# A change to a kernel

A Trainium2 kernel in raw Bass. Each change is traced through the code before it is run; then its result is given, and at the end why.

## The inputs

From the reference program:

~~~python
D_MODEL = 1024
BATCH = 1
SEQ = 512
DEPTH = 1
N_BRANCH = 4
BRANCH_W = 512
SSD_D_INNER = 512
SSD_HEAD_DIM = 64
SSD_HEADS = SSD_D_INNER // SSD_HEAD_DIM
SSD_GROUPS = 2
SSD_HPG = SSD_HEADS // SSD_GROUPS
SSD_STATE = 64
SSD_CONV = 4
SSD_CHUNK = 128
SSD_CONV_CH = SSD_D_INNER + 2 * SSD_GROUPS * SSD_STATE
DIL_PAIRS = ((128, 1), (512, 4), (2048, 16))
DIL_HPG = 4
DIL_HEAD_DIM = 128
DIL_HEADS = DIL_HPG * len(DIL_PAIRS)
DIL_BLOCK = 128
DIFF_HEADS = 4
DIFF_HEAD_DIM = 64
DIFF_QBLOCK = 128
HG_HEADS = 8
HG_KEY_DIM = 64
HG_VAL_DIM = BRANCH_W // HG_HEADS
HG_CHUNK = 64
N_EXPERTS = 64
N_EXPERT_GROUPS = 8
EXPERTS_PER_GROUP = N_EXPERTS // N_EXPERT_GROUPS
TOP_K = 2
D_EXPERT = 256
MOE_BLOCK = 128
NORM_EPS = 1e-6
MASK_VALUE = -1e30
IN_OFFSETS = tuple(sum(IN_WIDTHS[:i + 1]) for i in range(len(IN_WIDTHS) - 1))
D_IN = sum(IN_WIDTHS)
kernel_name = "hybrid_gated_ssd_dilated_diff_hgrn2_moe"
~~~

The reference program's inputs, by name, type and shape:

~~~text
x: float32 [1, 512, 1024]
c: float32 [1, 1024]
w_ada: float32 [1, 1024, 6144]
b_ada: float32 [1, 6144]
norm_mix_w: float32 [1, 1024]
norm_ffn_w: float32 [1, 1024]
w_in: float32 [1, 1024, 13576]
conv_w: float32 [1, 4, 768]
conv_b: float32 [1, 768]
ssd_dt_bias: float32 [1, 8]
ssd_a_log: float32 [1, 8]
ssd_d: float32 [1, 8]
ssd_norm_w: float32 [1, 512]
diff_lambda: float32 [1, 4, 64]
diff_subln_w: float32 [1, 128]
hgrn_lb_logits: float32 [1, 512]
hgrn_norm_w: float32 [1, 64]
w_merge: float32 [1, 4, 512, 1024]
w_out: float32 [1, 1024, 1024]
w_router: float32 [1024, 64]
router_bias: float32 [64]
w_expert_gate: float32 [1, 64, 1024, 256]
w_expert_up: float32 [1, 64, 1024, 256]
w_expert_down: float32 [1, 64, 256, 1024]
final_norm_w: float32 [1024]
~~~

## The kernel

This version passes the check below. Parts that the changes do not touch are left out, as marked.

~~~python
from contextlib import ExitStack
import concourse.bass as bass
from concourse import mybir
F32 = mybir.dt.float32
U32 = mybir.dt.uint32
ALU = mybir.AluOpType
ACT = mybir.ActivationFunctionType
AX_X = mybir.AxisListType.X
P = 128
T = 512
NT = T // P
D = 1024
KD = D // P
BW = 512
KB = BW // P
EPS = 1e-6
NEG = -1e30
SSD_H, SSD_P = 8, 64
CONV_CH, CONV_K = 768, 4
DIL_H, DIL_D = 4, 128
DIL_BLOCKS = 15
DIFF_H = 4
HG_H = 8
LEVELS = [1, 2, 4, 8, 16, 32, 64]
LAM_INIT = 0.8 - 0.6
N_EXP, GROUPS, F_EXP = 64, 8, 256
BLK = 96
MAX_BLOCKS = N_EXP + (2 * T - N_EXP) // BLK
E_SLOTS = 4
N_BLK = -(-MAX_BLOCKS // E_SLOTS) * E_SLOTS
MIN_BLOCKS = -(-2 * T // BLK)
AHEAD = 4
LIST_BLK = N_BLK + AHEAD
C_Z, C_XBC, C_DT = 0, 512, 1280
C_QB, C_KB, C_VB = 1288, 2824, 4360
C_QC, C_KC, C_VC = 5896, 6408, 6920
C_QD, C_FD, C_ID, C_GD = 7432, 7944, 8456, 8968
C_GATE = 9480
R_BADA, R_NMIX, R_NFFN, R_FIN, R_CONVB, R_CONVW, R_SSDN, R_SUBLN, R_HGN, R_LB = 0, 48, 56, 64, 72, 78, 102, 106, 107, 108
N_ROWS = 112
B_DTB, B_ALOG, B_DSK, B_LAM, B_RB = 0, 8, 16, 24, 280
N_BC = 344
ARENA = 27136
PLACES = {"open": (0, 11264), "merge": (0, 5120), "ssd": (0, 11264), "ssd_more": (17408, ARENA), "diff": (11264, 22528),
          "hg_in": (5120, 11264), "hg": (11264, ARENA), "dil": (5120, ARENA), "late": (5120, ARENA)}
class Order:
    def __init__(self, eng, own):
        self.eng, self.own, self.count = eng, own, {}
    def __call__(self, ins, sem=None):
        sem = self.own if sem is None else sem
        ins.then_inc(sem, 1)
        self.count[sem.name] = self.count.get(sem.name, 0) + 1
        self.eng.wait_ge(sem, self.count[sem.name])
    def free(self, ins, sem=None):
        sem = self.own if sem is None else sem
        ins.then_inc(sem, 1)
        self.count[sem.name] = self.count.get(sem.name, 0) + 1
def tokens_of(view, g, a):
    return view[:, P * a:P * a + P] if g == 0 else view.rearrange("p (i r) -> p r i", r=4)[:, a, :]
def build(nc, x, c, w_ada, b_ada, norm_mix_w, norm_ffn_w, w_in, conv_w, conv_b, ssd_dt_bias, ssd_a_log,
          ssd_d, ssd_norm_w, diff_lambda, diff_subln_w, hgrn_lb_logits, hgrn_norm_w, w_merge, w_out,
          w_router, router_bias, w_expert_gate, w_expert_up, w_expert_down, final_norm_w,
          h2_dram, y_dram, stat_dram, weight_dram, out):
    x_dram = x.rearrange("a (i p) d -> p (a i) d", p=P)
    out_dram = out.rearrange("a (i p) d -> p (a i) d", p=P)
    ada_dram = w_ada[0].rearrange("(p k) n -> p k n", p=P)
    in_dram = w_in[0].rearrange("(k p) n -> p k n", p=P)
    with ExitStack() as ctx:
        def sb(name, shape, dt=F32):
            return ctx.enter_context(nc.sbuf_tensor(name, shape, dt))
        def sem(name):
            return ctx.enter_context(nc.semaphore(name))
        proj_ps = [ctx.enter_context(nc.psum_tensor(f"proj_ps{i}", [P, 512], F32)) for i in range(2)]
        bank = [ctx.enter_context(nc.psum_tensor(f"bank{i}", [P, 512], F32)) for i in range(6)]
        ident = sb("ident", [P, P])
        ones = sb("ones", [P, P])
        upper = sb("upper", [P, P])
        upper_strict = sb("upper_strict", [P, P])
        causal = sb("causal", [P, P])
        band_prev = sb("band_prev", [P, P])
        apart = sb("apart", [P, P], U32)
        causal_4th = sb("causal_4th", [P, P])
        level_mask = sb("level_mask", [P, len(LEVELS), P])
        two_heads = sb("two_heads", [P, P])
        iota_exp = sb("iota_exp", [P, N_EXP])
        iota_grp = sb("iota_grp", [P, GROUPS])
        iota_blk = sb("iota_blk", [P, LIST_BLK])
        iota_row = sb("iota_row", [P, BLK])
        entry = sb("entry", [P, 2, 2, NT])
        rows = sb("rows", [N_ROWS, P])
        cols = sb("cols", [P, N_ROWS])
        bc_row = sb("bc_row", [1, N_BC])
        bc = sb("bc", [P, N_BC])
        mod = sb("mod", [P, 48])
        c_raw = sb("c_raw", [P, KD])
        c_act = sb("c_act", [P, KD])
        scale_mix = sb("scale_mix", [P, KD])
        ada_acc = [sb(f"ada_acc{i}", [P, 512]) for i in range(2)]
        scale_ffn = sb("scale_ffn", [P, KD])
        hT = sb("hT", [P, KD, T])
        branchT = sb("branchT", [P, 4 * KB, T])
        w_ring = [sb(f"w_ring{i}", [P, KD * 512]) for i in range(2)]
        small = sb("small", [P, 1024])
        arena = sb("arena", [P, ARENA])
        taken = {who: at for who, (at, _) in PLACES.items()}
        def place(who, n):
            at = taken[who]
            taken[who] = at + n
            assert taken[who] <= PLACES[who][1], (who, taken[who])
            return arena[:, at:at + n]
        w_slot = [w[:].rearrange("p (k n) -> p k n", k=KD) for w in w_ring]
        dve_order, act_order, pool_order = sem("dve_order"), sem("act_order"), sem("pool_order")
        consts_ready, apart_ready = sem("consts_ready"), sem("apart_ready")
        x_loaded, vec_loaded = sem("x_loaded"), sem("vec_loaded")
        w_loaded = [sem(f"w_loaded{i}") for i in range(2)]
        w_used, ada_done, ada_summed = sem("w_used"), sem("ada_done"), sem("ada_summed")
        ada_loaded = [sem(f"ada_loaded{i}") for i in range(2)]
        cols_turned, bc_spread = sem("cols_turned"), sem("bc_spread")
        c_ready = sem("c_ready")
        mod_copied = sem("mod_copied")
        xn_ready = sem("xn_ready")
        x_turned, h_ready = sem("x_turned"), sem("h_ready")
        proj_done, proj_out = sem("proj_done"), sem("proj_out")
        ssd_conv, ssd_act = sem("ssd_conv"), sem("ssd_act")
        ssd_turned, ssd_tok = sem("ssd_turned"), sem("ssd_tok")
        dt_abs, dt_exp, dt_arg, dt_ln = sem("dt_abs"), sem("dt_exp"), sem("dt_arg"), sem("dt_ln")
        adt_ready, acs_done, acs_ready = sem("adt_ready"), sem("acs_done"), sem("acs_ready")
        acs_exp = sem("acs_exp")
        ssd_score, ssd_diff, ssd_decay, ssd_m = sem("ssd_score"), sem("ssd_diff"), sem("ssd_decay"), sem("ssd_m")
        ssd_y, ssd_state, ssd_gated, squared = sem("ssd_y"), sem("ssd_state"), sem("ssd_gated"), sem("squared")
        z_act, var_ready, std_ready = sem("z_act"), sem("var_ready"), sem("std_ready")
        ssd_o, ssd_oT, ssd_out = sem("ssd_o"), sem("ssd_oT"), sem("ssd_out")
        ADA_FIRST, ADA = 4, 12
        x_tok = place("open", NT * D).rearrange("p (i d) -> p i d", i=NT)
        x_nrm = place("open", NT * D).rearrange("p (i d) -> p i d", i=NT)
        junk = place("open", D)
        ada_slot = [w_slot[0], w_slot[1]] + [branchT[:].rearrange("p c t -> p (c t)")[:, KD * 512 * i:KD * 512 * (i + 1)]
                                             .rearrange("p (k n) -> p k n", k=KD) for i in range(2)]
        ada_first = [place("open", 512) for _ in range(ADA_FIRST)]
        at = [0]
        def sm(n):
            at[0] += n
            assert at[0] <= 1024
            return small[:, at[0] - n:at[0]]
        x_sq, x_var, x_std, x_rstd = sm(NT), sm(NT), sm(NT), sm(NT)
        def over(ap, n):
            return ap.unsqueeze(1).to_broadcast([ap.shape[0], n, ap.shape[1]])
        def along(ap, n):
            return ap.unsqueeze(2).to_broadcast([ap.shape[0], ap.shape[1], n])
        PROJ = [("z", C_Z, 512, 4), ("xbc_a", C_XBC, 512, 4), ("xbc_b", C_XBC + 512, 264, 3),
# ... lines 151 to 154 left out
        N_BEFORE = len(PROJ)
        for g in range(3):
            PROJ += [(f"q_b{g}", C_QB + 512 * g, 512, 4), (f"k_b{g}", C_KB + 512 * g, 512, 4),
                     (f"v_b{g}", C_VB + 512 * g, 512, 4)]
        first_out = {name: sum(o for _, _, _, o in PROJ[:i]) for i, (name, _, _, _) in enumerate(PROJ)}
        outs_of = {name: o for name, _, _, o in PROJ}
        MERGE_ORDER = [0, 2, 3, 1]
        MERGE_UNITS = 4 * KD // 2
        UNITS = ["ada0", "ada1"] + [p[0] for p in PROJ[:N_BEFORE]]
        UNITS.remove(f"ada{ADA - 1}")
        UNITS += [f"merge{u}" for u in range(MERGE_UNITS // 2)] + [p[0] for p in PROJ[N_BEFORE:]]
        UNITS += [f"merge{u}" for u in range(MERGE_UNITS // 2, MERGE_UNITS)] + ["out0", "out1"]
        unit_of = {name: n for n, name in enumerate(UNITS)}
        def in_slot(name):
            n = unit_of[name]
            return 16 * sum(2 if u.startswith("merge") else 1 for u in UNITS[n % 2:n + 1:2])
        def out_ready(name):
            return first_out[name] + outs_of[name]
        def outputs(*names):
            return [(name, m) for name in names for m in range(outs_of[name])]
        merges = [("merge", t) for t in range(4 * KD)]
        work = outputs(*(p[0] for p in PROJ[3:N_BEFORE]))
        FILL = {"ssd": [work[a:b] for a, b in ((0, 4), (4, 6), (6, 8), (8, 10), (10, 12), (12, 14), (14, 16), (16, 18), (18, 19), (19, 20))],
# ... lines 178 to 180 left out
        def drained(points):
            taken_out, under_way = [], []
            for items in points:
                under_way = under_way + items
                taken_out.append(under_way[:-1])
                under_way = under_way[-1:]
            return taken_out + [under_way]
        DRAIN = {who: drained(points) for who, points in FILL.items()}
# ... lines 189 to 204 left out
        def hg_tiles(who="hg"):
            return place(who, NT * T).rearrange("p (n t) -> p n t", n=NT)
# ... lines 207 to 219 left out
        hg_sig, hg_f, hg_ln, hg_scan = sem("hg_sig"), sem("hg_f"), sem("hg_ln"), sem("hg_scan")
# ... lines 221 to 251 left out
        DIL_SCORES = []
# ... lines 253 to 302 left out
        UP_BANK = (bank[4], proj_ps[1])
# ... lines 304 to 325 left out
        TOKEN_MAJOR = {"z": 0, "v_c": 0, "i_d": 0, "g_d": 0, "v_b0": 0, "v_b1": 1, "v_b2": 2}
        tiles4 = lambda ap: [ap[:, n, :] for n in range(NT)]
        DEST = {"z": tiles4(z_tok), "xbc_a": [xbc_raw[:, i, 3:3 + T] for i in range(4)],
# ... lines 329 to 331 left out
        for g in range(3):
            DEST.update({f"q_b{g}": tiles4(dl_q), f"k_b{g}": tiles4(dl_k), f"v_b{g}": tiles4(dl_v[g])})
        for u in range(ADA_FIRST, ADA):
            DEST[f"ada{u}"] = [mod[:, 4 * u:4 * u + 4]]
        BRANCH_DONE = {0: ssd_out, KD: df_out, 2 * KD: hg_out, 3 * KD: dl_out}
        OUT_ORDER = [(0, 0), (1, 0), (0, 1), (1, 1), (2, 0), (2, 1), (3, 0), (3, 1)]
# ... lines 338 to 342 left out
        def _(sp):
            def load_vec(row, src, n):
                sp.dma_start(rows[row:row + n, :], src).then_inc(vec_loaded, 16)
# ... lines 346 to 348 left out
            load_vec(R_BADA, b_ada.rearrange("a (j q) -> (a j) q", q=P), 48)
            load_vec(R_NMIX, norm_mix_w.rearrange("a (j q) -> (a j) q", q=P), KD)
            load_vec(R_NFFN, norm_ffn_w.rearrange("a (j q) -> (a j) q", q=P), KD)
            load_vec(R_FIN, final_norm_w.rearrange("(j q) -> j q", q=P), KD)
            load_vec(R_CONVB, conv_b.rearrange("a (j q) -> (a j) q", q=P), 6)
            load_vec(R_CONVW, conv_w.rearrange("a k (j q) -> (a k j) q", q=P), 24)
            load_vec(R_SSDN, ssd_norm_w.rearrange("a (j q) -> (a j) q", q=P), KB)
            load_vec(R_SUBLN, diff_subln_w, 1)
            for half in range(2):
                sp.dma_start(rows[R_HGN:R_HGN + 1, 64 * half:64 * half + 64], hgrn_norm_w).then_inc(vec_loaded, 16)
            load_vec(R_LB, hgrn_lb_logits.rearrange("a (j q) -> (a j) q", q=P), KB)
            for at_, src in ((B_DTB, ssd_dt_bias), (B_ALOG, ssd_a_log), (B_DSK, ssd_d),
                             (B_LAM, diff_lambda.rearrange("a i n -> a (i n)")),
                             (B_RB, router_bias.rearrange("(a n) -> a n", a=1))):
                n = src.shape[1]
                sp.dma_start(bc_row[:, at_:at_ + n], src).then_inc(vec_loaded, 16)
            for u in range(ADA_FIRST):
                sp.dma_start(ada_slot[u], ada_dram[:, :, 512 * u:512 * u + 512]).then_inc(w_loaded[u] if u < 2 else ada_loaded[u - 2], 16)
            def slot_free(n):
                before = UNITS[n - 2]
                if n - 2 < 2:
                    sp.wait_ge(w_used, n - 1)
                elif before.startswith("ada"):
                    sp.wait_ge(ada_summed, int(before[3:]) - ADA_FIRST + 1)
                elif before.startswith("merge"):
                    sp.wait_ge(merge_done, 2 * int(before[5:]) + 2)
                else:
                    sp.wait_ge(proj_done, out_ready(before))
            columns = {name: (c0, width) for name, c0, width, _ in PROJ}
            for n, name in enumerate(UNITS[2:], 2):
                if name == "f_d":
                    sp.wait_ge(ssd_out, NT)
                    sp.dma_start(last_ada, ada_dram[:, :, 512 * (ADA - 1):512 * ADA]).then_inc(ada_loaded[0], 16)
                if name == f"merge{3 * MERGE_UNITS // 4 + 2}":
                    sp.wait_ge(dl_out, NT)
                    sp.dma_start(x2, x_dram).then_inc(x2_loaded, 16)
                slot_free(n)
                if name.startswith("merge"):
                    u = int(name[5:])
                    b, c0 = MERGE_ORDER[u // 4], 256 * (u % 4)
                    sp.dma_start(g_slot[n % 2], in_dram[:, :, C_GATE + b * D + c0:C_GATE + b * D + c0 + 256]).then_inc(w_loaded[n % 2], 16)
                    sp.dma_start(m_slot[n % 2], w_merge[0][b].rearrange("(k p) n -> p k n", p=P)[:, :, c0:c0 + 256]).then_inc(w_loaded[n % 2], 16)
                elif name.startswith("out"):
                    c0 = 512 * int(name[3:])
                    sp.dma_start(w_slot[n % 2], w_out[0].rearrange("(k p) n -> p k n", p=P)[:, :, c0:c0 + 512]).then_inc(w_loaded[n % 2], 16)
                elif name.startswith("ada"):
                    c0 = 512 * int(name[3:])
                    sp.dma_start(w_slot[n % 2], ada_dram[:, :, c0:c0 + 512]).then_inc(w_loaded[n % 2], 16)
                else:
                    c0, width = columns[name]
                    sp.dma_start(w_slot[n % 2][:, :, 0:width], in_dram[:, :, c0:c0 + width]).then_inc(w_loaded[n % 2], 16)
            sp.dma_start(m_ring[0].rearrange("p k n -> p (k n)")[:, 0:KD * N_EXP].rearrange("p (k e) -> p k e", k=KD),
                         w_router.rearrange("(k p) e -> p k e", p=P)).then_inc(router_loaded, 16)
# ... lines 402 to 409 left out
            def expert_weights(b, s, first):
                e = sp.value_load(blk_exp[0:1, bass.ds(b, 1)], min_val=0, max_val=N_EXP - 1)
                if not first:
                    sp.wait_ge(gu_done, 2 * b - 2 * (E_SLOTS - 1))
                for half, w in enumerate((w_expert_gate, w_expert_up)):
                    sp.dma_start(w_wide[s][:, half],
                                 w[0][bass.ds(e, 1)].rearrange("a (p k) f -> (a p) k f", k=KD)).then_inc(e_loaded[s], 16)
                if not first:
                    sp.wait_ge(down_done, b - (E_SLOTS - 1))
                sp.dma_start(w_down[s], w_expert_down[0][bass.ds(e, 1)].rearrange("a (p j) d -> (a p) j d", j=2))\
                  .then_inc(down_loaded[s], 16)
# ... lines 421 to 437 left out
        def _(pool):
# ... lines 439 to 476 left out
            for i in range(ADA - ADA_FIRST):
                name, acc = f"ada{ADA_FIRST + i}", ada_acc[i % 2]
                if name in unit_of:
                    w = w_slot[unit_of[name] % 2]
                    pool.wait_ge(w_loaded[unit_of[name] % 2], in_slot(name))
                else:
                    w = last_ada
                    pool.wait_ge(ada_loaded[0], 32)
                if i == 0:
                    pool.wait_ge(c_ready, 1)
                if i >= 2:
                    pool.wait_ge(proj_done, out_ready(f"ada{ADA_FIRST + i - 2}"))
                p(pool.tensor_tensor(w, w, along(c_act[:], 512), ALU.mult))
                p(pool.tensor_tensor(w[:, 0:4, :], w[:, 0:4, :], w[:, 4:8, :], ALU.add))
                p(pool.tensor_tensor(w[:, 0:2, :], w[:, 0:2, :], w[:, 2:4, :], ALU.add))
                p(pool.tensor_tensor(acc[:], w[:, 0, :], w[:, 1, :], ALU.add), ada_summed)
            pool.wait_ge(df_out, NT)
            pool.memset(hg_attn, 0.0).then_inc(hg_zeroed, 1)
# ... lines 495 to 510 left out
            def gather(b, s, n):
                pool.tensor_copy(blk_tok[s][:], blk_list[:, bass.ds(b, 1)]).then_inc(ids_ready, 1)
                pool.wait_ge(ids_ready, n + 1)
                pool.sem_inc(passed)
                pool.indirect_dma_start(out=xg[s][0:BLK, :], out_offset=None, in_=h2_dram,
                                        in_offset=bass.IndirectOffsetOnAxis(ap=blk_tok[s][:], axis=0)).then_inc(xg_loaded[s], 16)
            def scatter(b, s, n):
                pool.wait_ge(y_ready, 2 * b + 2)
                pool.tensor_copy(blk_dst[s][:], blk_list[:, bass.ds(b + LIST_BLK, 1)]).then_inc(ids_ready, 1)
                pool.wait_ge(ids_ready, n + 1)
                pool.sem_inc(passed)
                pool.indirect_dma_start(out=y_dram, out_offset=bass.IndirectOffsetOnAxis(ap=blk_dst[s][:], axis=0),
                                        in_=yb[s][0:BLK, :], in_offset=None, bounds_check=2 * T - 1, oob_is_err=False)\
                    .then_inc(y_stored[s], 16)
# ... lines 525 to 532 left out
                    b = AHEAD * it + s
                    with pool.If(b < n_valid):
                        pool.wait_ge(xg_turned, b + 1)
                        gather(b + AHEAD, s, 2 * b + AHEAD)
                        scatter(b, s % 2, 2 * b + AHEAD + 1)
        @block.tensor
        def _(pe):
            pe.wait_ge(consts_ready, 5)
            pe.wait_ge(vec_loaded, 16 * 17)
            pe.transpose(bank[2][:, 0:N_ROWS], rows[:], ident[0:N_ROWS, 0:N_ROWS]).then_inc(cols_turned, 1)
            pe.matmul(bank[3][:, 0:N_BC], ones[0:1, :], bc_row[:], start=True, stop=True).then_inc(bc_spread, 1)
            def sum_partitions(ps, c0, acc):
                for j in range(4):
                    mm = pe.matmul(ps[:, c0 + j:c0 + j + 1], acc[:, P * j:P * j + P], ones[:, 0:1], start=True, stop=True)
                return mm
            for u in range(ADA_FIRST):
                pe.wait_ge(w_used, u + 1)
                sum_partitions(bank[4], 4 * u, ada_first[u]).then_inc(ada_done, 1)
            pe.wait_ge(xn_ready, NT)
            for k in range(KD):
                if k >= 2:
                    pe.wait_ge(h_ready, k - 1)
                for i in range(NT):
                    mm = pe.transpose(bank[k % 2][:, P * i:P * i + P], x_nrm[:, i, P * k:P * k + P], ident[:])
                mm.then_inc(x_turned, 1)
            pe.wait_ge(h_ready, KD)
            def at_unit(name):
                n = unit_of[name]
                pe.wait_ge(w_loaded[n % 2], in_slot(name))
                return n % 2
            def project(name, m):
                o = first_out[name] + m
                ps = proj_ps[o % 2]
                if not name.startswith("ada"):
                    w = w_slot[unit_of[name] % 2]
                if name.startswith("ada"):
                    pe.wait_ge(ada_summed, int(name[3:]) - ADA_FIRST + 1)
                elif m == 0:
                    at_unit(name)
                if o >= 2:
                    pe.wait_ge(proj_out, o - 1)
                if name.startswith("ada"):
                    mm = sum_partitions(ps, 0, ada_acc[int(name[3:]) % 2])
                elif (name, m) == ("xbc_b", 2):
                    for a in range(NT):
                        for k in range(KD):
                            mm = pe.matmul(ps[:, 8 * a:8 * a + 8], hT[:, k, P * a:P * a + P], w[:, k, 256:264],
                                           start=(k == 0), stop=(k == KD - 1))
                elif name in TOKEN_MAJOR:
                    for k in range(KD):
                        mm = pe.matmul(ps[:], tokens_of(hT[:, k, :], TOKEN_MAJOR[name], m), w[:, k, :], start=(k == 0), stop=(k == KD - 1))
                else:
                    for k in range(KD):
                        mm = pe.matmul(ps[:], w[:, k, P * m:P * m + P], hT[:, k, :], start=(k == 0), stop=(k == KD - 1))
                mm.then_inc(proj_done, 1)
            def merge(t):
# ... lines 589 to 595 left out
                if t:
                    pe.wait_ge(gate_out, t)
                c0 = P * (t % 2)
                for k in range(KD):
                    mm = pe.matmul(proj_ps[0][:], g_slot[slot][:, k, c0:c0 + P], hT[:, k, :], start=(k == 0), stop=(k == KD - 1))
                mm.then_inc(gate_done, 1)
                if t:
                    pe.wait_ge(merge_mul, t)
                for k in range(KB):
                    mm = pe.matmul(proj_ps[1][:], m_slot[slot][:, k, c0:c0 + P], branchT[:, b * KB + k, :], start=(k == 0), stop=(k == KB - 1))
                mm.then_inc(merge_done, 1)
            def emit(items):
                for name, m in items:
                    if name == "merge":
                        merge(m)
                    else:
                        project(name, m)
# ... lines 613 to 615 left out
            for i in range(NT):
                if i >= 2:
                    pe.wait_ge(ssd_tok, i - 1)
                for t in range(4):
                    mm = pe.transpose(bank[i % 2][:, P * t:P * t + P], xbcT[:, t, P * i:P * i + P], ident[:])
                mm.then_inc(ssd_turned, 1)
            for i in range(NT):
                mm = pe.transpose(bank[2][:, P * i:P * i + P], xbcT[:, 4, P * i:P * i + P], ident[:])
            mm.then_inc(ssd_turned, 1)
            pe.wait_ge(adt_ready, 1)
# ... lines 626 to 660 left out
            DF_STEPS = [(i, h) for i in range(NT) for h in range(DIFF_H)]
            pe.wait_ge(proj_out, out_ready("v_c"))
            pe.wait_ge(ssd_out, NT)
            def df_scores(n):
                i, h = DF_STEPS[n]
                if n >= 2:
                    pe.wait_ge(df_masked, 2 * n - 2)
                for m in range(2):
                    s = slice(64 * m, 64 * m + 64)
                    mm = pe.matmul(bank[2 * (n % 2) + m][:, 0:P * (i + 1)], df_q[s, h, P * i:P * i + P],
                                   df_k[s, h, 0:P * (i + 1)], start=True, stop=True)
                mm.then_inc(df_score, 1)
# ... lines 673 to 722 left out
            for i in range(NT):
# ... lines 724 to 743 left out
                for j in range(KB):
                    mm = pe.transpose(bank[2][:, P * j:P * j + P], hg_o[:, P * j:P * j + P], ident[:])
                mm.then_inc(hg_oT, 1)
            for g in range(3):
# ... lines 748 to 752 left out
                if g == 0:
                    pe.wait_ge(hg_out, NT)
                for n, (gg, j, _, tiles, prev) in enumerate(DIL_SCORES):
                    if gg != g:
                        continue
                    if n >= 4:
                        pe.wait_ge(dl_masked, n - 3)
                    for c_, a in enumerate(tiles):
                        mm = pe.matmul(bank[n % 4][:, P * c_:P * c_ + P], tokens_of(dl_q[:, j, :], g, a),
                                       tokens_of(dl_k[:, j, :], g, a - 1 if prev else a), start=True, stop=True)
                    mm.then_inc(dl_score, 1)
            emit(FILL["dil"][0])
            for j in range(DIL_H):
# ... lines 766 to 768 left out
                for b in range(DIL_BLOCKS):
                    mm = pe.transpose(bank[b // 4][:, P * (b % 4):P * (b % 4) + P], dl_p[:, j, b, :], ident[:])
                    if b % 4 == 3 or b == DIL_BLOCKS - 1:
                        mm.then_inc(dl_turned, 1)
                emit(FILL["dil"][1 + j])
                pe.wait_ge(dl_copied, 4 * j + 4)
                if j >= 2:
                    pe.wait_ge(dl_out, j - 1)
                y = bank[4 + j % 2][:]
                s = slice(P * j, P * j + P)
                for b in range(DIL_BLOCKS):
                    g, a, key = ((0, b, b) if b < 4 else (0, b - 3, b - 4) if b < 7 else
                                 (1, b - 7, b - 7) if b < 11 else (2, b - 11, b - 11))
                    mm = pe.matmul(tokens_of(y, g, a), dl_v[g][:, key, s], dl_pT[:, b, :],
                                   start=(b == 0), stop=(b == DIL_BLOCKS - 1), skip_group_check=True)
                mm.then_inc(dl_y, 1)
            emit(merges[3 * KD:])
            pe.wait_ge(mod_copied, 2)
            for v, (src, c0) in enumerate(((mod, 16), (scale_ffn, 0), (mod, 24), (mod, 40), (cols, R_FIN))):
                if v == 1:
                    pe.wait_ge(scale2_ready, 1)
                for half in range(2):
                    q = 2 * v + half
                    if q >= 2:
                        pe.wait_ge(row_ready, q - 1)
                    for j in range(4):
                        at_ = c0 + 4 * half + j
                        mm = pe.matmul(bank[2 + q % 2][:, P * j:P * j + P], src[:, at_:at_ + 1].to_broadcast([P, P]), ident[:],
                                       start=True, stop=True)
                    mm.then_inc(row_spread, 1)
            pe.wait_ge(merge_out, 32)
            w_r = m_ring[0].rearrange("p k n -> p (k n)")[:, 0:KD * N_EXP].rearrange("p (k e) -> p k e", k=KD)
            def turn_h2(i):
                pe.wait_ge(h2_ready, i + 1)
                if i:
                    pe.wait_ge(h2T_ready, 2 * i)
                for k in range(KD):
                    mm = pe.transpose(bank[k // 4][:, P * (k % 4):P * (k % 4) + P], h2[:, i, P * k:P * k + P], ident[:])
                mm.then_inc(h2_turned, 1)
            def route(i):
                pe.wait_ge(h2T_ready, 2 * i + 2)
                if i == 0:
                    pe.wait_ge(router_loaded, 16)
                for k in range(KD):
                    mm = pe.matmul(bank[2][:, N_EXP * i:N_EXP * i + N_EXP], h2T[:, k, P * i:P * i + P], w_r[:, k, :],
                                   start=(k == 0), stop=(k == KD - 1))
                mm.then_inc(routed, 1)
            for o, (i, half) in enumerate(OUT_ORDER):
                if o == 6:
                    turn_h2(0)
                if o == 7:
                    route(0)
                    turn_h2(1)
                n = unit_of[f"out{half}"]
                if i == 0:
                    at_unit(f"out{half}")
                if o >= 2:
                    pe.wait_ge(o_out, o - 1)
# ... lines 827 to 853 left out
            def turn_rows(b, s, first=False):
                pe.wait_ge(xg_loaded[s], 4 * (b - s) + 16)
                if not first:
                    pe.wait_ge(xgT_ready, b)
                pe.sem_inc(passed)
                half = KD // 2
                for k in range(KD):
                    mm = pe.transpose(bank[k // half][:, BLK * (k % half):BLK * (k % half) + BLK], xg[s][0:BLK, :].rearrange("p (q k) -> p k q", k=KD)[:, k, :],
                                      ident[0:BLK, 0:BLK])
                mm.then_inc(xg_turned, 1)
            def expert(b, s):
# ... lines 865 to 876 left out
                if not (isinstance(b, int) and b == 0):
                    pe.wait_ge(y_ready, 2 * b)
                for half in range(2):
                    for j in range(2):
                        mm = pe.matmul((bank[5], proj_ps[0])[half][0:BLK, :], e_hid[:, j, :],
                                       w_down[s][:, j, 512 * half:512 * half + 512], start=(j == 0), stop=(j == 1))
                mm.then_inc(down_done, 1)
            assert AHEAD == E_SLOTS
# ... lines 885 to 893 left out
        def _(act):
# ... lines 895 to 898 left out
            for i in range(NT):
                a_(act.activation(junk, x_tok[:, i, :], ACT.Square, accum_out=x_sq[:, i:i + 1]))
            act.wait_ge(var_ready, 1)
            a_(act.activation(x_std, x_var, ACT.Sqrt), std_ready)
            def drain(items):
                for name, m in items:
                    if name == "merge":
                        act.wait_ge(gate_done, m + 1)
                        if m >= 2:
                            act.wait_ge(merge_out, m - 1)
                        act.activation(gate_sb[:, m % 2, :], proj_ps[0][:], ACT.Sigmoid).then_inc(gate_out, 1)
                    else:
                        o, dst = first_out[name] + m, DEST[name][m]
                        act.wait_ge(proj_done, o + 1)
                        act.activation(dst, proj_ps[o % 2][:, 0:dst.shape[-1]], ACT.Copy).then_inc(proj_out, 1)
            act.wait_ge(h_ready, KD)
            drain(outputs("z", "xbc_a", "xbc_b"))
            for t in range(6):
                act.wait_ge(ssd_conv, t + 1)
                act.activation(xbcT[:, t, :], xbcT[:, t, :], ACT.Silu, bias=cols[:, R_CONVB + t:R_CONVB + t + 1])\
                   .then_inc(ssd_act, 1)
                if t % 2:
                    drain(DRAIN["ssd"][0][t // 2:t // 2 + 1])
            act.activation(z_tok, z_tok, ACT.Silu).then_inc(z_act, 1)
            act.wait_ge(dt_abs, 1)
            act.activation(dt_e, dt_a, ACT.Exp).then_inc(dt_exp, 1)
            act.activation(a_neg, bc[:, B_ALOG:B_ALOG + 8], ACT.Exp).then_inc(dt_exp, 1)
            act.wait_ge(dt_arg, 1)
            act.activation(dt_e, dt_e, ACT.Ln).then_inc(dt_ln, 1)
            for i in range(NT + 1):
                act.wait_ge(ssd_turned, i + 1)
# ... lines 930 to 949 left out
            def df_exp(n):
                i = n // DIFF_H
                act.wait_ge(df_masked, 2 * n + 2)
                if n >= 2:
                    act.wait_ge(df_mixed, n - 1)
                for m in range(2):
                    v = 2 * (n % 2) + m
                    act.activation(df_s[:, n % 2, m, 0:P * (i + 1)], df_s[:, n % 2, m, 0:P * (i + 1)], ACT.Exp,
                                   bias=df_nmax[:, v:v + 1], accum_out=df_den[:, v:v + 1]).then_inc(df_prob, 1)
            df_exp(0)
            for n in range(NT * DIFF_H):
# ... lines 961 to 984 left out
            drain(DRAIN["hg"][0][1:2])
            act.wait_ge(hg_scan, 16)
            act.activation(hg_last, hg_cum.rearrange("p n (i t) -> p (n i) t", t=P)[:, :, P - 1], ACT.Exp).then_inc(hg_expl, 1)
            act.wait_ge(hg_kgarg, 1)
# ... lines 989 to 1035 left out
            for v, dst in enumerate((bc_gate1, bc_scale2, bc_shift2, bc_gate2, bc_final)):
                for half in range(2):
                    q = 2 * v + half
                    act.wait_ge(row_spread, q + 1)
                    act.activation(dst[:, 512 * half:512 * half + 512], bank[2 + q % 2][:], ACT.Copy).then_inc(row_ready, 1)
            def sum_squares(i):
                act.wait_ge(o_out, OUT_ORDER.index((i, 1)) + 1)
                act.wait_ge(squared, 3 * NT + i)
                act.activation(yb[0], x2[:, i, :], ACT.Square, accum_out=f_sq[:, i:i + 1]).then_inc(squared, 1)
                act.wait_ge(var_ready, 1 + 3 * NT + i + 1)
                act.activation(f_std[:, i:i + 1], f_var[:, i:i + 1], ACT.Sqrt).then_inc(std_ready, 1)
            def h2T_out(i):
                act.wait_ge(h2_turned, i + 1)
                act.activation(h2T[:, 4:8, P * i:P * i + P], bank[1][:].rearrange("p (k t) -> p k t", k=4), ACT.Copy).then_inc(h2T_ready, 1)
# ... lines 1050 to 1059 left out
            def rows_out(b, s):
                act.wait_ge(xg_turned, b + 1)
                for half in range(2):
                    copy = act.activation(xgT[s][:, 4 * half:4 * half + 4, :], bank[half][:, 0:4 * BLK].rearrange("p (k t) -> p k t", k=4), ACT.Copy)
                copy.then_inc(xgT_ready, 1)
            def expert_act(b, s):
                act.wait_ge(gu_done, 2 * b + 1)
                act.activation(e_act, bank[2 + s % 2][:, 0:2 * BLK].rearrange("p (j t) -> p j t", j=2), ACT.Silu).then_inc(gu_act, 1)
                rows_out(b + 1, 1 - s)
# ... lines 1069 to 1076 left out
            def store(i):
                act.wait_ge(out_ready_, i + 1)
                act.dma_start(out_dram[:, i, :], out_ring[i]).then_inc(out_stored, 16)
# ... lines 1080 to 1089 left out
        def _(dve):
            d = Order(dve, dve_order)
            dve.wait_ge(apart_ready, 1)
            d(dve.tensor_scalar(apart[:], apart[:], 3, None, ALU.bitwise_and))
            d(dve.tensor_scalar(causal_4th[:], apart[:], 0.0, NEG, ALU.is_gt, ALU.mult))
            dve.wait_ge(cols_turned, 1)
            d(dve.tensor_copy(cols[:], bank[2][:, 0:N_ROWS]))
            dve.wait_ge(bc_spread, 1)
            d(dve.tensor_copy(bc[:], bank[3][:, 0:N_BC]))
            dve.wait_ge(act_order, NT)
            d(dve.tensor_scalar(x_var, x_sq, 1.0 / D, EPS, ALU.mult, ALU.add), var_ready)
            dve.wait_ge(std_ready, 1)
            d(dve.reciprocal(x_rstd, x_std))
            for i in range(NT):
                d(dve.tensor_scalar(x_nrm[:, i, :], x_tok[:, i, :], x_rstd[:, i:i + 1], None, ALU.mult), xn_ready)
            dve.wait_ge(c_ready, 1)
            for u in range(ADA_FIRST):
                w, acc = ada_slot[u], ada_first[u]
                dve.wait_ge(w_loaded[u] if u < 2 else ada_loaded[u - 2], 16)
                d(dve.tensor_scalar(acc, w[:, 0, :], c_act[:, 0:1], None, ALU.mult))
                for k in range(1, KD):
                    d(dve.scalar_tensor_tensor(acc, w[:, k, :], c_act[:, k:k + 1], acc, ALU.mult, ALU.add),
                      w_used if k == KD - 1 else None)
            dve.wait_ge(ada_done, ADA_FIRST)
            d(dve.tensor_tensor(mod[:, 0:16], bank[4][:, 0:16], cols[:, 0:16], ALU.add), mod_copied)
            d(dve.scalar_tensor_tensor(scale_mix[:], mod[:, 8:16], 1.0, cols[:, R_NMIX:R_NMIX + KD], ALU.add, ALU.mult))
            for k in range(KD):
                dve.wait_ge(x_turned, k + 1)
                d(dve.tensor_scalar(hT[:, k, :], bank[k % 2][:], scale_mix[:, k:k + 1], mod[:, k:k + 1],
                                    ALU.mult, ALU.add), h_ready)
            dve.wait_ge(proj_out, out_ready("xbc_b"))
            d(dve.memset(xbc_raw[:, :, 0:3], 0.0))
            for t, k in [(t0 + t1, k) for t0 in (0, 2, 4) for k in range(CONV_K) for t1 in range(2)]:
                    step = d.free if t % 2 == 0 else d
                    w = cols[:, R_CONVW + 6 * k + t:R_CONVW + 6 * k + t + 1]
                    if k == 0:
                        step(dve.tensor_scalar(xbcT[:, t, :], xbc_raw[:, t, 0:T], w, None, ALU.mult))
                    else:
                        step(dve.scalar_tensor_tensor(xbcT[:, t, :], xbc_raw[:, t, k:k + T], w, xbcT[:, t, :], ALU.mult, ALU.add),
                          ssd_conv if k == CONV_K - 1 else None)
            d(dve.tensor_tensor(dt_raw.rearrange("p (i h) -> p i h", h=8), dt_raw.rearrange("p (i h) -> p i h", h=8),
                                over(bc[:, B_DTB:B_DTB + 8], NT), ALU.add))
            d(dve.scalar_tensor_tensor(dt_a, dt_raw, -1.0, dt_raw, ALU.mult, ALU.min), dt_abs)
            dve.wait_ge(dt_exp, 2)
            d(dve.tensor_scalar(dt_e, dt_e, 1.0, None, ALU.add), dt_arg)
# ... lines 1135 to 1144 left out
            for i in range(NT):
                e = slice(8 * i, 8 * i + 8)
                dve.wait_ge(ssd_score, i + 1)
                if i:
# ... lines 1149 to 1195 left out
            def df_mask(n):
                i = n // DIFF_H
                dve.wait_ge(df_score, n + 1)
                own = slice(P * i, P * i + P)
                for m in range(2):
                    s, ps, v = df_s[:, n % 2, m, :], bank[2 * (n % 2) + m], 2 * (n % 2) + m
                    (d.free if i else d)(dve.scalar_tensor_tensor(s[:, own], ps[:, own], 0.125, causal[:], ALU.mult, ALU.add))
                    if i:
                        d(dve.tensor_scalar(s[:, 0:P * i], ps[:, 0:P * i], 0.125, None, ALU.mult))
                    d(dve.tensor_reduce(df_nmax[:, v:v + 1], s[:, 0:P * (i + 1)], AX_X, ALU.max, negate=True), df_masked)
# ... lines 1206 to 1230 left out
            def add_in(items):
                for _, t in items:
                    dve.wait_ge(gate_out, t + 1)
                    dve.wait_ge(merge_done, t + 1)
                    d(dve.tensor_tensor(gate_sb[:, t % 2, :], gate_sb[:, t % 2, :], proj_ps[1][:], ALU.mult), merge_mul)
                    dst = merged[:, t % KD, :]
                    if t < KD:
                        d(dve.tensor_copy(dst, gate_sb[:, t % 2, :]), merge_out)
                    else:
                        d(dve.tensor_tensor(dst, dst, gate_sb[:, t % 2, :], ALU.add), merge_out)
            lbl = cols[:, R_LB:R_LB + KB]
            d(dve.tensor_tensor(lb_e, lbl, lbl, ALU.subtract), exp_arg)
            dve.wait_ge(exp_out, 2)
            d(dve.reciprocal(lb_r, lb_e))
            d(dve.tensor_tensor(lb_r, lb_r, lb_e, ALU.mult))
            d(dve.tensor_tensor(lb, lb_r, lb_r, ALU.subtract))
            d(dve.tensor_scalar(lb_rest, lb, -1.0, 1.0, ALU.mult, ALU.add))
            dve.wait_ge(hg_sig, 1)
            for n in range(NT):
                d(dve.tensor_scalar(hg_k[:, n, :], hg_k[:, n, :], lb_rest[:, n:n + 1], lb[:, n:n + 1], ALU.mult, ALU.add), hg_f)
            add_in(DRAIN["hg"][0][0:1])
            dve.wait_ge(hg_ln, 1)
            d(dve.tensor_scalar(hg_k, hg_k, -1.0, 1.0, ALU.mult, ALU.add))
            for n in range(NT):
                for i in range(NT):
                    s = slice(P * i, P * i + P)
                    d.free(dve.tensor_tensor_scan(hg_cum[:, n, s], ones[:], hg_log[:, n, s], 0.0, ALU.mult, ALU.add), hg_scan)
            add_in(DRAIN["hg"][0][1:2])
            cum16 = hg_cum.rearrange("p n (i t) -> p (n i) t", t=P)
            as16 = lambda ap: ap.rearrange("p n (i t) -> p (n i) t", t=P)
            d(dve.tensor_tensor(as16(hg_qk[0]), along(cum16[:, :, P - 1], P), cum16, ALU.subtract), hg_kgarg)
            dve.wait_ge(hg_expk, 1)
            d(dve.tensor_tensor(hg_qk[0], hg_qk[0], hg_k, ALU.mult), hg_kg)
            dve.wait_ge(hg_expq, 1)
            dve.wait_ge(hg_silu, 2)
            d(dve.tensor_tensor(hg_qg, hg_qg, hg_q, ALU.mult), hg_qgr)
            add_in(DRAIN["hg"][0][2:])
            dve.wait_ge(hg_zeroed, 1)
            def pick(lv):
                mask = ident[:] if lv == 0 else level_mask[:, lv - 1, :]
                for i in range(NT):
                    for s in range(2):
                        q = 8 * lv + 2 * i + s
                        dve.wait_ge(hg_score, q + 1)
                        (d if (i, s) == (NT - 1, 1) else d.free)(dve.copy_predicated(hg_attn[:, i, s], over(mask.bitcast(U32), NT),
                                              bank[q % 6][:].rearrange("p (n q) -> p n q", n=NT)), hg_pick)
# ... lines 1277 to 1294 left out
            for i in range(NT):
# ... lines 1296 to 1314 left out
                d(dve.tensor_scalar(branchT[:, 3 * KB:4 * KB, P * i:P * i + P], bank[2][:].rearrange("p (j t) -> p j t", j=KB),
                                    cols[:, R_HGN:R_HGN + 1], None, ALU.mult), hg_out)
            d(dve.tensor_tensor(causal_4th[:], causal_4th[:], causal[:], ALU.min))
            scale = DIL_D ** -0.5
            for n, (g, j, b0, tiles, prev) in enumerate(DIL_SCORES):
                dve.wait_ge(dl_score, n + 1)
                c_ = len(tiles)
# ... lines 1322 to 1363 left out
            def out_tile(o):
                i, half = OUT_ORDER[o]
                s = slice(512 * half, 512 * half + 512)
                dve.wait_ge(o_done, o + 1)
                tmp = gate_sb[:, o % 2, :]
                d(dve.tensor_tensor(tmp, bank[4 + o % 2][:], bc_gate1[:, s], ALU.mult))
                d(dve.tensor_tensor(x2[:, i, s], x2[:, i, s], tmp, ALU.add), o_out)
            def norm_tile(i):
                v = slice(i, i + 1)
                dve.wait_ge(squared, 3 * NT + i + 1)
                d(dve.tensor_scalar(f_var[:, v], f_sq[:, v], 1.0 / D, EPS, ALU.mult, ALU.add), var_ready)
                dve.wait_ge(std_ready, 1 + 3 * NT + i + 1)
                d(dve.reciprocal(f_rstd[:, v], f_std[:, v]))
                d(dve.scalar_tensor_tensor(h2[:, i, :], x2[:, i, :], f_rstd[:, v], bc_scale2, ALU.mult, ALU.mult))
                d(dve.tensor_tensor(h2[:, i, :], h2[:, i, :], bc_shift2, ALU.add), h2_ready)
            def h2T_out(i):
                dve.wait_ge(h2_turned, i + 1)
                d(dve.tensor_copy(h2T[:, 0:4, P * i:P * i + P], bank[0][:].rearrange("p (k t) -> p k t", k=4)), h2T_ready)
# ... lines 1382 to 1467 left out
            def expert_dve(b, s, first):
                dve.wait_ge(gu_act, b + 1)
                dve.wait_ge(gu_done, 2 * b + 2)
                dve.tensor_tensor(e_hid, e_act, UP_BANK[s % 2][:, 0:2 * BLK].rearrange("p (j t) -> p j t", j=2), ALU.mult)\
                   .then_inc(hid_ready, 1)
                dve.wait_ge(down_done, b + 1)
                if not first:
                    dve.wait_ge(y_stored[s], 8 * (b - s))
                for half in range(2):
                    c = slice(512 * half, 512 * half + 512)
                    dve.tensor_tensor(yb[s][0:BLK, c], (bank[5], proj_ps[0])[half][0:BLK, :], bc_gate2[0:BLK, c], ALU.mult).then_inc(y_ready, 1)
            for s in range(2):
                expert_dve(s, s, True)
# ... lines 1481 to 1485 left out
            def last_norm(i):
                v = slice(NT + i, NT + i + 1)
                dve.wait_ge(squared, 4 * NT + i + 1)
                d(dve.tensor_scalar(f_var[:, v], f_sq[:, v], 1.0 / D, EPS, ALU.mult, ALU.add), var_ready)
                dve.wait_ge(std_ready, 1 + 4 * NT + i + 1)
                d(dve.reciprocal(f_rstd[:, v], f_std[:, v]))
                d(dve.scalar_tensor_tensor(out_ring[i], x2[:, i, :], f_rstd[:, v], bc_final, ALU.mult, ALU.mult), out_ready_)
# ... lines 1493 to 1500 left out
_INS = ["x", "c", "w_ada", "b_ada", "norm_mix_w", "norm_ffn_w", "w_in", "conv_w", "conv_b", "ssd_dt_bias",
# ... lines 1502 to 1504 left out
def kernel(**inputs):
# ... lines 1506 to 1510 left out
    for name in _INS:
        a = np.ascontiguousarray(inputs[name])
        arrays[f"in_{name}"] = a
        args.append(nc.dram_tensor(f"in_{name}", a.shape, mybir.dt.from_np(a.dtype), kind="ExternalInput").ap())
    for name, shape, dt in (("h2_rows", (T, D), F32),
                            ("y_rows", (2 * T, D), F32), ("dil_stats", (2, T, 8), F32),
                            ("dil_weights", (2, T, 4), F32)):
        args.append(nc.dram_tensor(name, shape, dt, kind="Internal").ap())
    args.append(nc.dram_tensor("out", (1, T, D), F32, kind="ExternalOutput").ap())
# ... lines 1520 to 1523 left out
~~~

## The check

Each version is built for the chip and then run in the instruction-level simulator with its race detector on. The run must end, and the outputs must be finite and agree with the reference within bounds. A version can fail by a data race, a semaphore race, a deadlock, NaN or inf, wrong values, a read of memory that it has not written, or a refusal by the build. The simulator fills memory that was never written with NaN and refuses most reads of bytes that still belong to an earlier tile.

## Change 1, to the kernel above

~~~diff
--- before.py
+++ after.py
@@ -72,6 +72,8 @@
             return ctx.enter_context(nc.semaphore(name))
         proj_ps = [ctx.enter_context(nc.psum_tensor(f"proj_ps{i}", [P, 512], F32)) for i in range(2)]
         bank = [ctx.enter_context(nc.psum_tensor(f"bank{i}", [P, 512], F32)) for i in range(6)]
+        MOD_BANK = (bank[4], proj_ps[1])
+        X_BANK = [bank[0], bank[1], bank[2], bank[3], bank[5], proj_ps[0], bank[0], bank[1]]
         ident = sb("ident", [P, P])
         ones = sb("ones", [P, P])
         upper = sb("upper", [P, P])
@@ -113,7 +115,7 @@
         consts_ready, apart_ready = sem("consts_ready"), sem("apart_ready")
         x_loaded, vec_loaded = sem("x_loaded"), sem("vec_loaded")
         w_loaded = [sem(f"w_loaded{i}") for i in range(2)]
-        w_used, ada_done, ada_summed = sem("w_used"), sem("ada_done"), sem("ada_summed")
+        w_used, ada_done, ada_summed, scale1_ready = sem("w_used"), sem("ada_done"), sem("ada_summed"), sem("scale1_ready")
         ada_loaded = [sem(f"ada_loaded{i}") for i in range(2)]
         cols_turned, bc_spread = sem("cols_turned"), sem("bc_spread")
         c_ready = sem("c_ready")
@@ -131,6 +133,7 @@
         z_act, var_ready, std_ready = sem("z_act"), sem("var_ready"), sem("std_ready")
         ssd_o, ssd_oT, ssd_out = sem("ssd_o"), sem("ssd_oT"), sem("ssd_out")
         ADA_FIRST, ADA = 4, 12
+        ADA_HEAD = [0, 2, 1, 3]
         x_tok = place("open", NT * D).rearrange("p (i d) -> p i d", i=NT)
         x_nrm = place("open", NT * D).rearrange("p (i d) -> p i d", i=NT)
         junk = place("open", D)
@@ -362,8 +365,8 @@
                              (B_RB, router_bias.rearrange("(a n) -> a n", a=1))):
                 n = src.shape[1]
                 sp.dma_start(bc_row[:, at_:at_ + n], src).then_inc(vec_loaded, 16)
-            for u in range(ADA_FIRST):
-                sp.dma_start(ada_slot[u], ada_dram[:, :, 512 * u:512 * u + 512]).then_inc(w_loaded[u] if u < 2 else ada_loaded[u - 2], 16)
+            for q, u in enumerate(ADA_HEAD):
+                sp.dma_start(ada_slot[q], ada_dram[:, :, 512 * u:512 * u + 512]).then_inc(w_loaded[q] if q < 2 else ada_loaded[q - 2], 16)
             def slot_free(n):
                 before = UNITS[n - 2]
                 if n - 2 < 2:
@@ -545,16 +548,19 @@
                 for j in range(4):
                     mm = pe.matmul(ps[:, c0 + j:c0 + j + 1], acc[:, P * j:P * j + P], ones[:, 0:1], start=True, stop=True)
                 return mm
-            for u in range(ADA_FIRST):
-                pe.wait_ge(w_used, u + 1)
-                sum_partitions(bank[4], 4 * u, ada_first[u]).then_inc(ada_done, 1)
+            def turn_x(k):
+                for i in range(NT):
+                    mm = pe.transpose(X_BANK[k][:, P * i:P * i + P], x_nrm[:, i, P * k:P * k + P], ident[:])
+                mm.then_inc(x_turned, 1)
             pe.wait_ge(xn_ready, NT)
-            for k in range(KD):
-                if k >= 2:
-                    pe.wait_ge(h_ready, k - 1)
-                for i in range(NT):
-                    mm = pe.transpose(bank[k % 2][:, P * i:P * i + P], x_nrm[:, i, P * k:P * k + P], ident[:])
-                mm.then_inc(x_turned, 1)
+            for k in range(KD - 2):
+                turn_x(k)
+            for q, u in enumerate(ADA_HEAD):
+                pe.wait_ge(w_used, q + 1)
+                sum_partitions(MOD_BANK[q // 2], 4 * u, ada_first[q]).then_inc(ada_done, 1)
+                if q >= 2:
+                    pe.wait_ge(h_ready, q - 1)
+                    turn_x(KD - 4 + q)
             pe.wait_ge(h_ready, KD)
             def at_unit(name):
                 n = unit_of[name]
@@ -783,7 +789,7 @@
                                    start=(b == 0), stop=(b == DIL_BLOCKS - 1), skip_group_check=True)
                 mm.then_inc(dl_y, 1)
             emit(merges[3 * KD:])
-            pe.wait_ge(mod_copied, 2)
+            pe.wait_ge(mod_copied, 1)
             for v, (src, c0) in enumerate(((mod, 16), (scale_ffn, 0), (mod, 24), (mod, 40), (cols, R_FIN))):
                 if v == 1:
                     pe.wait_ge(scale2_ready, 1)
@@ -911,6 +917,10 @@
                         o, dst = first_out[name] + m, DEST[name][m]
                         act.wait_ge(proj_done, o + 1)
                         act.activation(dst, proj_ps[o % 2][:, 0:dst.shape[-1]], ACT.Copy).then_inc(proj_out, 1)
+            for k in (0, 1, 2, 3, 6, 7):
+                act.wait_ge(x_turned, k + 1)
+                act.wait_ge(scale1_ready, k // 4 + 1)
+                act.activation(hT[:, k, :], X_BANK[k][:], ACT.Identity, scale=scale_mix[:, k:k + 1], bias=mod[:, k:k + 1]).then_inc(h_ready, 1)
             act.wait_ge(h_ready, KD)
             drain(outputs("z", "xbc_a", "xbc_b"))
             for t in range(6):
@@ -1103,20 +1113,29 @@
             for i in range(NT):
                 d(dve.tensor_scalar(x_nrm[:, i, :], x_tok[:, i, :], x_rstd[:, i:i + 1], None, ALU.mult), xn_ready)
             dve.wait_ge(c_ready, 1)
-            for u in range(ADA_FIRST):
-                w, acc = ada_slot[u], ada_first[u]
-                dve.wait_ge(w_loaded[u] if u < 2 else ada_loaded[u - 2], 16)
+            def ada_sum(q):
+                w, acc = ada_slot[q], ada_first[q]
+                dve.wait_ge(w_loaded[q] if q < 2 else ada_loaded[q - 2], 16)
                 d(dve.tensor_scalar(acc, w[:, 0, :], c_act[:, 0:1], None, ALU.mult))
                 for k in range(1, KD):
                     d(dve.scalar_tensor_tensor(acc, w[:, k, :], c_act[:, k:k + 1], acc, ALU.mult, ALU.add),
                       w_used if k == KD - 1 else None)
-            dve.wait_ge(ada_done, ADA_FIRST)
-            d(dve.tensor_tensor(mod[:, 0:16], bank[4][:, 0:16], cols[:, 0:16], ALU.add), mod_copied)
-            d(dve.scalar_tensor_tensor(scale_mix[:], mod[:, 8:16], 1.0, cols[:, R_NMIX:R_NMIX + KD], ALU.add, ALU.mult))
-            for k in range(KD):
+            def modulation(half):
+                dve.wait_ge(ada_done, 2 * half + 2)
+                for c0 in (4 * half, KD + 4 * half):
+                    d(dve.tensor_tensor(mod[:, c0:c0 + 4], MOD_BANK[half][:, c0:c0 + 4], cols[:, c0:c0 + 4], ALU.add))
+                k = slice(4 * half, 4 * half + 4)
+                d(dve.scalar_tensor_tensor(scale_mix[:, k], mod[:, KD + 4 * half:KD + 4 * half + 4], 1.0,
+                                           cols[:, R_NMIX + 4 * half:R_NMIX + 4 * half + 4], ALU.add, ALU.mult), scale1_ready)
+            for q in range(3):
+                ada_sum(q)
+            modulation(0)
+            ada_sum(3)
+            modulation(1)
+            dve.wait_ge(h_ready, 4)
+            for k in (4, 5):
                 dve.wait_ge(x_turned, k + 1)
-                d(dve.tensor_scalar(hT[:, k, :], bank[k % 2][:], scale_mix[:, k:k + 1], mod[:, k:k + 1],
-                                    ALU.mult, ALU.add), h_ready)
+                dve.tensor_scalar(hT[:, k, :], X_BANK[k][:], scale_mix[:, k:k + 1], mod[:, k:k + 1], ALU.mult, ALU.add).then_inc(h_ready, 1)
             dve.wait_ge(proj_out, out_ready("xbc_b"))
             d(dve.memset(xbc_raw[:, :, 0:3], 0.0))
             for t, k in [(t0 + t1, k) for t0 in (0, 2, 4) for k in range(CONV_K) for t1 in range(2)]:
@@ -1255,6 +1274,7 @@
                 for i in range(NT):
                     s = slice(P * i, P * i + P)
                     d.free(dve.tensor_tensor_scan(hg_cum[:, n, s], ones[:], hg_log[:, n, s], 0.0, ALU.mult, ALU.add), hg_scan)
+            dve.wait_ge(hg_scan, 16)
             add_in(DRAIN["hg"][0][1:2])
             cum16 = hg_cum.rearrange("p n (i t) -> p (n i) t", t=P)
             as16 = lambda ap: ap.rearrange("p n (i t) -> p (n i) t", t=P)
~~~

### Trace

**Step 1: the hunks in order.**
- `MOD_BANK = (bank[4], proj_ps[1])` and an eight-entry `X_BANK` name existing PSUM tensors. `X_BANK[6]` and `X_BANK[7]` are `bank[0]` and `bank[1]` again.
- One semaphore is added, `scale1_ready`.
- `ADA_HEAD = [0, 2, 1, 3]` is the new order of the first four modulation units.
- SP loads unit `u` into `ada_slot[q]` and increments the semaphore of position `q`.
- PE transposes x chunks 0..5 first, then does the four sums, with chunks 6 and 7 after sums 2 and 3.
- PE's later wait on `mod_copied` falls from 2 to 1.
- ACT writes `hT` chunks 0, 1, 2, 3, 6, 7 with `ACT.Identity`.
- DVE splits the modulation into halves and writes chunks 4 and 5 only.
- DVE waits for `hg_scan` 16 after the scans.

**Step 2: do loads, slots and columns match?** The positions give q0=u0 in w slot 0, q1=u2 in w slot 1, q2=u1 and q3=u3 in the two `branchT` areas. `ada_sum(q)` waits for 16 on the same semaphore that SP increments for `q`, and reads `ada_slot[q]`. SP's reuse test, `sp.wait_ge(w_used, n - 1)`, needs 1 for slot 0 and 2 for slot 1. `w_used` rises once per `q`, in q order, so those values mean slots 0 and 1 are read out. `in_slot` counts DMAs per slot, still one each, and `last_ada` still brings `ada_loaded[0]` to 32.

Columns: q0 writes `bank[4]` 0:4, q1 writes `bank[4]` 8:12, q2 writes `proj_ps[1]` 4:8, q3 writes `proj_ps[1]` 12:16. `modulation(0)` reads 0:4 and 8:12 of `bank[4]`; `modulation(1)` reads 4:8 and 12:16 of `proj_ps[1]`. All were written. Each matmul has `start=True` on its own column. The Trainium skill's PSUM page says such a matmul clears the bits over the bank and not the data, so finished columns survive. The indices agree.

**Step 3: can PE write bank 2 or 3 while DVE still copies `cols` or `bc`?** PE's earlier outputs there are the row transpose and the broadcast. `turn_x(2)` and `turn_x(3)` now overwrite them. PE first executes `pe.wait_ge(xn_ready, NT)`. DVE issues the `xn_ready` operations after `d(dve.tensor_copy(cols...))` and `d(dve.tensor_copy(bc...))`, and `Order.__call__` waits for each to complete. Therefore `xn_ready` at 4 implies that both copies are over.

**Step 4: a cycle among PE, DVE and ACT?** Run by hand:
- DVE finishes `x_nrm`, so PE turns chunks 0..5 and `x_turned` reaches 6. None of these six banks is repeated.
- DVE runs `ada_sum(0..2)`, bringing `w_used` to 1, 2, 3. PE does q0 and q1, so `ada_done` is 2. For q2 PE needs `w_used` 3, then waits for `h_ready` 1.
- `modulation(0)` needs only `ada_done` 2, and raises `scale1_ready` to 1. ACT chunks 0..3 need `x_turned` 1..4 and `scale1_ready` 1, all available, so `h_ready` goes to 4.
- PE turns chunk 6 (`x_turned` 7). DVE's `ada_sum(3)` gives `w_used` 4; PE q3 brings `ada_done` to 4, waits for `h_ready` 2 and turns chunk 7.
- `modulation(1)` gives `scale1_ready` 2. ACT chunks 6 and 7 need `x_turned` 7 and 8 and `scale1_ready` 2. DVE needs `h_ready` 4, then `x_turned` 5 and 6. The total is 8.

Every wait has an earlier provider, so no cycle forms in the head.

**Step 5: two engines increment `h_ready`; can a wait be met by the wrong one?** PE uses 1 and 2 as proof that ACT has read banks 0 and 1. DVE increments only after `dve.wait_ge(h_ready, 4)`, so increments 1..4 can come only from ACT's chunks 0..3, in its FIFO order. Increments 5..8 may mix chunks 4, 5, 6 and 7, yet the remaining printed waits ask for `KD` = 8, which needs all of them. That DVE wait keeps the low thresholds unambiguous.

**Step 6: PSUM bank overlap.** The skill's PSUM page makes two engines in one bank and quadrant at once an error, even for different columns.
- While DVE reads `bank[4]` in `modulation(0)`, PE can move on to q2, which writes `proj_ps[1]`, and ACT reads `bank[0..3]`. After q1 PE does not use `bank[4]` in the head.
- `modulation(1)` reads `proj_ps[1]` after `ada_done` 4; PE then only turns chunk 7 into `bank[1]`.
- Chunk 6 into `bank[0]` follows ACT's read of chunk 0 (`h_ready` 1); chunk 7 into `bank[1]` follows chunk 1 (`h_ready` 2).
- DVE reads `bank[5]` and `proj_ps[0]` while ACT is in banks 0 and 1.
- The first projection has no `proj_out` wait for o = 0 and 1. It writes `proj_ps[0]` and `proj_ps[1]` after `pe.wait_ge(h_ready, KD)`. That count includes DVE chunks 4 and 5, whose increments come after DVE's `modulation(1)`, itself awaited by `d`.

No pair is left unordered.

**Step 7: does ACT read complete `mod` and `scale_mix`?** The two `mod` adds use `d`, so each is complete before the `scale_mix` operation issues, and that operation carries `scale1_ready`. Chunks 0..3 read `mod[:, 0:4]` and `scale_mix[:, 0:4]` at value 1; chunks 6 and 7 read the second half at value 2. DVE's later writes touch other columns. DVE's own chunks 4 and 5 follow the awaited second half, which answers the vector page's stale-scalar warning. The ACTIVATE page gives `func(scale * in + bias)` with `[128,1]` pointers for both, and PSUM is a legal source; the arithmetic equals the removed `tensor_scalar`.

**Step 8: arena reuse.** ACT's drain writes SSD buffers over the "open" range, where PE read `x_nrm` and `ada_first`. ACT waits for `h_ready` 8, which includes DVE increments after `ada_done` 4 and all eight `x_turned`. Those reads are finished.

**Step 9: `mod_copied` and the scans.** The head's increment is gone, so the one later increment implied by the old threshold 2 now stands at 1; `Order` recounts its own waits. Its producer line is left out, and so would be any other waiter; the only printed waiter was adjusted consistently.

`hg_scan` gets 16 increments from 4 × 4 scans, each without a later dependence, so the new wait ends; it also covers the subsequent `hg_cum` reads.

**Step 10: forecast.** The riskiest access is PE's reuse of `bank[0]` and `bank[1]` for chunks 6 and 7 under a semaphore shared by two engines. `dve.wait_ge(h_ready, 4)` with `pe.wait_ge(h_ready, q - 1)` closes it. The residual doubt is an unseen wait on `mod_copied`. The version should pass.

Verdict before the run: it passes the check (chance of passing: 90 in 100).

### Result

The version passed the check.

## Why change 1 passed

A near version failed with a data race:

~~~text
PsumBankConflict: PSUM bank conflict (core 0): DVE READ(bank4) and the earlier PE WRITE(bank4) both use PSUM bank 6, partitions 0-31, and nothing orders them: the earlier instruction is PE instruction #42 and engine DVE is only synchronized with PE instructions through #38.
Prior Instruction I-923 :  PE Matmult out=[dt.float32@bank4_set+7:[[512, 128], [1, 1]]] in=[dt.float32@ones_set:[[128, 128], [1, 1]], dt.float32@arena_set+10624:[[27136, 128], [1, 128]]] start_tensor_calc=True stop_tensor_calc=True tile_size=(128, 128) tile_position=(0, 0)  update:S[ada_done]++1
[cut]
~~~

From that version to this one:

~~~diff
--- before.py
+++ after.py
@@ -73,5 +73,6 @@
         proj_ps = [ctx.enter_context(nc.psum_tensor(f"proj_ps{i}", [P, 512], F32)) for i in range(2)]
         bank = [ctx.enter_context(nc.psum_tensor(f"bank{i}", [P, 512], F32)) for i in range(6)]
-        X_BANK = [bank[0], bank[1], bank[2], bank[3], bank[5], proj_ps[0], proj_ps[1], bank[0]]
+        MOD_BANK = (bank[4], proj_ps[1])
+        X_BANK = [bank[0], bank[1], bank[2], bank[3], bank[5], proj_ps[0], bank[0], bank[1]]
         ident = sb("ident", [P, P])
         ones = sb("ones", [P, P])
@@ -553,11 +554,12 @@
                 mm.then_inc(x_turned, 1)
             pe.wait_ge(xn_ready, NT)
-            for k in range(KD - 1):
+            for k in range(KD - 2):
                 turn_x(k)
             for q, u in enumerate(ADA_HEAD):
                 pe.wait_ge(w_used, q + 1)
-                sum_partitions(bank[4], 4 * u, ada_first[q]).then_inc(ada_done, 1)
-            pe.wait_ge(h_ready, 1)
-            turn_x(KD - 1)
+                sum_partitions(MOD_BANK[q // 2], 4 * u, ada_first[q]).then_inc(ada_done, 1)
+                if q >= 2:
+                    pe.wait_ge(h_ready, q - 1)
+                    turn_x(KD - 4 + q)
             pe.wait_ge(h_ready, KD)
             def at_unit(name):
@@ -1122,5 +1124,5 @@
                 dve.wait_ge(ada_done, 2 * half + 2)
                 for c0 in (4 * half, KD + 4 * half):
-                    d(dve.tensor_tensor(mod[:, c0:c0 + 4], bank[4][:, c0:c0 + 4], cols[:, c0:c0 + 4], ALU.add))
+                    d(dve.tensor_tensor(mod[:, c0:c0 + 4], MOD_BANK[half][:, c0:c0 + 4], cols[:, c0:c0 + 4], ALU.add))
                 k = slice(4 * half, 4 * half + 4)
                 d(dve.scalar_tensor_tensor(scale_mix[:, k], mod[:, KD + 4 * half:KD + 4 * half + 4], 1.0,
~~~

The easiest place to break is DVE reading the first half of the modulation while PE continues with the third sum. `modulation(0)` waits only for `ada_done` 2, and the third sum needs only `w_used` 3, which `ada_sum(2)` has already given.

In the near version all four sums wrote `bank[4]`. Its message shows a PE matmul at `bank4_set+7`, reading arena 10624. That is q=2, u=1, j=3: column 4·1+3, and `ada_first[2]` at 10240 plus 384. DVE was synchronized only through PE #38; #42 fits the last of the next four matmuls. The columns differ, but the message objects to the shared bank 6 and partitions 0-31. The PSUM page gives the same rule: two engines on one bank and quadrant must be ordered, disjoint columns included.

Here `MOD_BANK[q // 2]` sends q=2 and q=3 to `proj_ps[1]`, and `MOD_BANK[half]` reads them there after `ada_done` 4. `X_BANK` no longer uses `proj_ps[1]`; chunks 6 and 7 reuse banks 0 and 1 after `h_ready` 1 and 2. The first projections wait for `h_ready` 8, which includes DVE's increments after `modulation(1)`.

The kernel before the change also put all sums in `bank[4]`, protected by `dve.wait_ge(ada_done, ADA_FIRST)`. How either version behaves on a chip: not run.

The trace in hindsight. Step 6 decided it: q2 goes to `proj_ps[1]` while DVE reads `bank[4]`, the very pair in the near version's message. One detail there is false: "ACT reads `bank[0..3]`" during that read. `d` awaits both adds before the operation that raises `scale1_ready`, and ACT waits for that, so ACT cannot yet be reading them. The finding is unaffected.

Step 10 called the reuse of banks 0 and 1 riskiest; the run that failed broke at the sum bank instead. Step 9 rested on the left-out `mod_copied` producer, and step 8 on left-out SSD placements. The pass settles, in the simulator, the doubt about an unseen `mod_copied` wait. The remaining printed counts hold: `h_ready` 8, `ada_done` 4, `hg_scan` 16.

To carry over. When a wait for all PE sums is split so that a reader starts after half of them, check that the sums still to come write another PSUM bank than the one being read, or that PE first waits until the reader has finished; disjoint columns of the same bank and partitions do not suffice.
